# A change to a kernel

A Trainium2 kernel in Tile. Each change is traced through the code before it is run; then its result is given, and at the end why.

## The inputs

From the reference program:

~~~python
D_MODEL = 1024
BATCH = 1
SEQ = 512
DEPTH = 1
DEC_BATCH = 8
DEC_SEQ = 1
PAST_LEN = 4096
PAGE_SIZE = 128
RW_HEAD = 64
RW_HEADS = D_MODEL // RW_HEAD
D_RW = RW_HEADS * RW_HEAD
R_DECAY = 64
R_AAA = 64
R_GATE = 128
GN_EPS = 64e-5
D_LRU = D_MODEL
LRU_BLOCKS = 16
LRU_BS = D_LRU // LRU_BLOCKS
CONV_W = 4
LRU_C = 8.0
N_MEM = 256
XA_HEADS = 4
XA_HEAD = D_MODEL // XA_HEADS
D_FF = 4 * D_MODEL
ALPHA = (2 * DEPTH) ** 0.25
BETA = (8 * DEPTH) ** -0.25
LN_EPS = 1e-5
C_R = 0
C_K = C_R + D_RW
C_V = C_K + D_RW
C_W = C_V + D_RW
C_A = C_W + R_DECAY
C_G = C_A + R_AAA
N_SHIFT = C_G + R_GATE
C_U = N_SHIFT
C_Y = C_U + D_LRU
C_GATE = C_Y + D_LRU
N_IN = C_GATE + 2 * D_MODEL
kernel_name = 'rwkv7_rglru_gated_hybrid_step'
~~~

The reference program's inputs, by name, type and shape:

~~~text
x_prompt: float32 [1, 512, 1024]
x_sample: float32 [8, 1, 1024]
mem_prompt: float32 [1, 256, 1024]
cache_mem_k: float32 [1, 8, 256, 4, 256]
cache_mem_v: float32 [1, 8, 256, 4, 256]
state_rwkv: float32 [1, 8, 16, 64, 64]
state_rwkv_shift: float32 [1, 8, 3328]
state_lru_h: float32 [1, 8, 1024]
state_lru_conv: float32 [1, 8, 3, 1024]
w_in: float32 [1, 1024, 7424]
mu_shift: float32 [1, 3328]
rw_w0: float32 [1, 1024]
rw_w2: float32 [1, 64, 1024]
rw_a0: float32 [1, 1024]
rw_a2: float32 [1, 64, 1024]
rw_g2: float32 [1, 128, 1024]
rw_k_k: float32 [1, 16, 64]
rw_k_a: float32 [1, 16, 64]
rw_r_k: float32 [1, 16, 64]
rw_lnx_g: float32 [1, 16, 64]
rw_lnx_b: float32 [1, 16, 64]
rw_proj: float32 [1, 1024, 1024]
lru_conv_w: float32 [1, 4, 1024]
lru_conv_b: float32 [1, 1024]
lru_wa: float32 [1, 16, 64, 64]
lru_ba: float32 [1, 1024]
lru_wx: float32 [1, 16, 64, 64]
lru_bx: float32 [1, 1024]
lru_lambda: float32 [1, 1024]
lru_proj: float32 [1, 1024, 1024]
mix_gate_b: float32 [1, 2, 1024]
w_out_mix: float32 [1, 1024, 1024]
ln1_g: float32 [1, 1024]
ln1_b: float32 [1, 1024]
xa_wq: float32 [1, 1024, 1024]
xa_wk: float32 [1, 1024, 1024]
xa_wv: float32 [1, 1024, 1024]
xa_wo: float32 [1, 1024, 1024]
ln2_g: float32 [1, 1024]
ln2_b: float32 [1, 1024]
mlp_up: float32 [1, 1024, 4096]
mlp_down: float32 [1, 4096, 1024]
ln3_g: float32 [1, 1024]
ln3_b: float32 [1, 1024]
~~~

## The kernel

This version passes the check below. Parts that the changes do not touch are left out, as marked.

~~~python
from contextlib import ExitStack, contextmanager
import math
import concourse.bass as bass
import concourse.tile as tile
from concourse import mybir
from concourse.masks import make_identity
F32 = mybir.dt.float32
F32R = mybir.dt.float32r
AF = mybir.ActivationFunctionType
OP = mybir.AluOpType
AX = mybir.AxisListType
PSUM = bass.MemoryType.PSUM
DRAM = bass.MemoryType.DRAM
D = 1024
KT = D // 128
S = 512
NB = 8
T = S + NB
HA, HB = 256, 264
C = 64
NC_ = S // C
NSH = 3328
N_MEM = 256
XH = 4
XD = 256
ALPHA = 2.0 ** 0.25
LN_EPS = 1e-5
GN_EPS = 64e-5
KAPPA = -0.5 * math.exp(-0.5)
GC = math.sqrt(0.044715)
GS = math.sqrt(2.0 / math.pi)
def build(tc, d, dbg=None):
    nc = tc.nc
    ACT, DVE, POOL, SP = nc.scalar, nc.vector, nc.gpsimd, nc.sync
    class PE:
        pinned = False
        @staticmethod
        def matmul(*a, **k):
            r = nc.tensor.matmul(*a, **k)
            return tc.keep_in_program_order(r) if PE.pinned else r
        @staticmethod
        def transpose(*a, **k):
            r = nc.tensor.transpose(*a, **k)
            return tc.keep_in_program_order(r) if PE.pinned else r
    @contextmanager
    def pinned():
        PE.pinned = True
        yield
        PE.pinned = False
    root = ExitStack()
    const = root.enter_context(tc.tile_pool(name="const", bufs=1))
    ps_mm = root.enter_context(tc.tile_pool(name="ps_mm", bufs=2, space=PSUM))
    ps_1 = root.enter_context(tc.tile_pool(name="ps_1", bufs=2, space=PSUM))
    ps_c = root.enter_context(tc.tile_pool(name="ps_c", bufs=1, space=PSUM))
    dram = root.enter_context(tc.tile_pool(name="dram", bufs=1, space=DRAM))
    wraw = root.enter_context(tc.tile_pool(name="wraw", bufs=2))
    wsp = root.enter_context(tc.tile_pool(name="wsp", bufs=3))
    def mmps():
        return ps_mm.tile([128, 2, 512], F32, tag="mm", name="mm")
    def ps1():
        return ps_1.tile([128, 512], F32, tag="ps", name="ps")
    def psc(s):
        return ps_c.tile([128, 512], F32, tag=f"ch{s}", name="ch")
    nr4 = [0]
    def ps4():
        nr4[0] += 1
        return ps1() if nr4[0] % 2 else psc(nr4[0] // 2 % 2)
    raws = [wraw]
    def split_w(src, shape, pool):
        raws.append(raws.pop(0))
        raw = state.pop("early", None)
        if raw is None:
            raw = raws[-1].tile([128, *shape], F32, tag="wr", name="wr")
            SP.dma_start(out=raw, in_=src)
        h = pool.tile([128, *shape], F32R, tag="wh", name="wh")
        l = pool.tile([128, *shape], F32R, tag="wl", name="wl")
        a = ACT.copy(h, raw)
        if state["behind"]:
            tc.keep_in_program_order(a)
        DVE.tensor_tensor(l, raw, h.bitcast(F32), op=OP.subtract)
        return h, l
    side = {"n": 0, "chain": None, "every": 16, "queue": [], "qevery": 11}
    def beat():
        side["n"] += 1
        if side["chain"] and side["n"] % side["every"] == 0:
            if next(side["chain"], side) is side:
                side["chain"] = None
        if side["queue"] and side["n"] % side["qevery"] == side["qevery"] // 2:
            if next(side["queue"][0], side) is side:
                side["queue"].pop(0)
    def drain_to(g):
        while g in side["queue"]:
            for _ in side["queue"].pop(0):
                pass
    def drain(what="queue"):
        if what == "chain":
            for _ in side["chain"] or ():
                pass
            side["chain"] = None
        else:
            while side["queue"]:
                for _ in side["queue"].pop(0):
                    pass
    def mm3(out, w, x, ks, sl, first=True, last=True):
        (wh, wl), (xh, xl) = w, x
        n = 0
        for kw, kx in ks:
            for a, b in ((wh, xh), (wh, xl), (wl, xh)):
                PE.matmul(out, a[:, kw], b[:, kx, sl], start=first and n == 0, stop=last and n == 3 * len(ks) - 1)
                n += 1
                beat()
    KK = [(k, k) for k in range(KT)]
    HT = T // 2
    def mm_full(w, x, na=HA, ks=KK, wsl=None):
        p = mmps()
        if wsl is not None:
            w = (w[0][:, :, wsl], w[1][:, :, wsl])
        mm3(p[:, 0, 0:na], w, x, ks, slice(0, na))
        mm3(p[:, 1, 0:T - na], w, x, ks, slice(na, T))
        return p
    AHEAD = 2
    units = []
    state = {"prep": 0, "run": 0, "later": [], "x": None, "half": 0, "behind": False}
    def unit(src, fn, shape=(KT, 128), extra=0):
        units.append([src, fn, shape, extra, None])
    def wunit(name, c0, fn, extra=0):
        unit(d[name][0][:, c0:c0 + 128].rearrange("(k p) n -> p k n", p=128), fn, extra=extra)
    def prep(n):
        while state["prep"] < min(n, len(units)):
            u = units[state["prep"]]
            u[4] = split_w(u[0], u[2], state["x"][u[3] - 1] if u[3] else wsp)
            state["prep"] += 1
    def later(f, n=1):
        state["later"].append((state["run"] + n, f))
    def flush(all_=True):
        due = [f for n, f in state["later"] if all_ or n <= state["run"]]
        state["later"] = [] if all_ else [e for e in state["later"] if e[0] > state["run"]]
        for f in due:
            f()
    def adv(n=1):
        for _ in range(n):
            i = state["run"]
            if i >= len(units):
                return
            prep(i + 1 + AHEAD)
            u = units[i]
            state["run"] += 1
            u[1](u[4])
            u[4] = None
            flush(False)
    def halves(*items):
        base = state["run"]
        for it in items:
            if isinstance(it, tuple):
                u = units[base + it[0]]
                prep(base + it[0] + 1)
                u[1](u[4], it[1])
                if it[1]:
                    u[4] = None
                    state["run"] += 1
            elif isinstance(it, int):
                state["behind"] = True
                prep(base + it)
                state["behind"] = False
            else:
                it()
    def hs(half, *ks):
        return [(k, half) for k in ks]
    HS = (slice(0, HA), slice(HA, T))
    def halfps():
        n = state["half"]
# ... lines 172 to 175 left out
    def prod(w, x, half, epi, ks=None, wsl=slice(0, 128)):
        ks = ks or KK
        if half is None:
            p = mm_full(w, x, HT, ks, wsl)
            epi(lambda t: v2(t), p[:, :, 0:HT])
        else:
            cs = HS[half]
# ... lines 183 to 189 left out
    xp = root.enter_context(tc.tile_pool(name="xp", bufs=1))
    xH = xp.tile([128, KT, T], F32R, name="xH")
    xL = xp.tile([128, KT, T], F32R, name="xL")
    X = (xH, xL)
    LR = root.enter_context(tc.tile_pool(name="LR", bufs=1))
    A = ExitStack()
    wk = A.enter_context(tc.tile_pool(name="wk", bufs=1))
# ... lines 197 to 223 left out
    for g in range(ng):
        if g % 4 == 0:
            sg = LR.tile([128, T], F32, tag="ti" if g else "tr", name="sg")
# ... lines 227 to 268 left out
    for j in range(KT):
# ... lines 270 to 272 left out
        ACT.copy(xH[:, j, 0:S], p)
        DVE.tensor_tensor(xL[:, j, 0:S], p, xH[:, j, 0:S].bitcast(F32), op=OP.subtract)
        if j == 1:
# ... lines 276 to 279 left out
            ACT.copy(xH[:, :, S:T], pv)
            DVE.tensor_tensor(xL[:, :, S:T], pv, xH[:, :, S:T].bitcast(F32), op=OP.subtract)
# ... lines 282 to 300 left out
    hba, hbx, hgb, c4, c4h = dpar("hba", 8), dpar("hbx", 8), dpar("hgb", 16), dpar("c4", 8), dpar("c4h", 8)
# ... lines 302 to 311 left out
    SR = wk.tile([128, KT, NB], F32, name="SR")
    SI = wk.tile([128, KT, NB], F32, name="SI")
# ... lines 314 to 318 left out
    def late_params():
        for g in range(1, ng):
            par_rows(g)
        DVE.tensor_scalar(hba, par("lru_ba", 0, 8), 0.5, None, op0=OP.mult)
        DVE.tensor_scalar(hbx, par("lru_bx", 0, 8), 0.5, None, op0=OP.mult)
        DVE.tensor_scalar(hgb, par("gate_b", 0, 16), 0.5, None, op0=OP.mult)
        lam = par("lru_lambda", 0, 8)
        sp = LR.tile([128, T], F32, tag="a0", name="sp")
        t = [sp[:, 8 * i:8 * i + 8] for i in range(6)]
        DVE.tensor_scalar(t[0], lam, -1.0, None, op0=OP.mult)
        DVE.tensor_tensor(t[1], t[0], lam, op=OP.min)
        DVE.tensor_scalar(t[0], t[0], 0.0, None, op0=OP.max)
        ACT.activation(t[2], t[1], AF.Exp)
        DVE.tensor_scalar(t[3], t[2], 2.0, None, op0=OP.add)
        DVE.reciprocal(t[4], t[3])
        DVE.tensor_tensor(t[2], t[2], t[4], op=OP.mult)
        DVE.tensor_tensor(t[3], t[2], t[2], op=OP.mult)
# ... lines 336 to 339 left out
        DVE.tensor_tensor(t[4], t[4], t[2], op=OP.mult)
        DVE.scalar_tensor_tensor(t[5], t[4], 2.0, t[0], op0=OP.mult, op1=OP.add)
        DVE.tensor_scalar(c4, t[5], -4.0, None, op0=OP.mult)
        DVE.tensor_scalar(c4h, t[5], 2.0, None, op0=OP.mult)
    wk2 = A.enter_context(tc.tile_pool(name="wk2", bufs=1, reuse_waits="tile"))
    EO = A.enter_context(tc.tile_pool(name="EO", bufs=2, reuse_waits="tile"))
    E = A.enter_context(tc.tile_pool(name="E", bufs=1, reuse_waits="tile"))
    Cs = ExitStack()
    Cp = Cs.enter_context(tc.tile_pool(name="Cp", bufs=1, side="right"))
# ... lines 349 to 377 left out
    def shifted(p, tile_i, out):
        m = mst[nshift[0] % 2]
        nshift[0] += 1
        ACT.activation(v2(m[:, 1:S + 1]), p[:, :, 0:HA], AF.Identity, scale=par("mu_shift", tile_i))
        ACT.copy(SP9[:, tile_i, :], p[:, 1, HA - 1:HB])
        DVE.scalar_tensor_tensor(v2(out), p[:, :, 0:HA], omu[:, tile_i:tile_i + 1], v2(m[:, 0:S]),
                                 op0=OP.mult, op1=OP.add)
    def sample_shift(out, t0, n):
        prev = PT[:, off["shift"]:off["shift"] + 208].rearrange("p (b t) -> p t b", b=NB)[:, t0:t0 + n, :]
        cur = SP9[:, t0:t0 + n, 1:9]
        mu = par("mu_shift", t0, n).unsqueeze(2).to_broadcast([128, n, NB])
        DVE.tensor_tensor(out, prev, cur, op=OP.subtract)
        DVE.tensor_tensor(out, out, mu, op=OP.mult)
        DVE.tensor_tensor(out, out, cur, op=OP.add)
    def et(tag, bufs=None, pool=None):
        if pool is LR:
            return LR.tile([128, T], F32, tag=tag, name=tag)[:, 0:S]
        return (pool or E).tile([128, S], F32, tag=tag, name=tag, bufs=bufs)
    def ch(ap):
        return ap.rearrange("p (c t) -> p c t", t=C)
    pair = {}
    def u_code(ti):
        cd = cd2 if ti == 25 else LR.tile([128, T], F32, tag="ya", name="cd1")
        def run(w):
            if ti == 24:
                p = mmps()
                for k in range(KT):
                    for b, sl in enumerate(HS):
                        mm3(p[:, b, 0:sl.stop - sl.start], w, X, [(k, k)], sl, first=k == 0, last=k == KT - 1)
            else:
                p = mm_full(w, X)
            shifted(p, ti, cd[:, 0:S])
            code(slice(0, S))
            def samples():
                sample_shift(cd[:, S:T].unsqueeze(1), ti, 1)
                code(slice(S, T))
            later(samples, 5)
        def code(cs):
            if ti == 24:
                ACT.activation(cd[0:64, cs], cd[0:64, cs], AF.Tanh)
                ACT.copy(cdH[:, cs], cd[:, cs])
                DVE.tensor_tensor(cdL[:, cs], cd[:, cs], cdH[:, cs].bitcast(F32), op=OP.subtract)
            else:
                ACT.activation(cd2[:, cs], cd2[:, cs], AF.Tanh, scale=0.5)
                DVE.tensor_scalar(cd2[:, cs], cd2[:, cs], 0.5, 0.5, op0=OP.mult, op1=OP.add)
        wunit("w_in", ti * 128, run)
    def u_rkv(q, j):
        def run(w):
            s, nm = j % 2, "rkv"[q]
            o = et(nm + str(s))
            shifted(mm_full(w, X), q * KT + j, o)
            pair.setdefault(j, {})[nm] = o
        wunit("w_in", q * D + j * 128, run)
    def u_W(J):
        for q, s in ((1, 0), (1, 1), (0, 0), (2, 0), (0, 1), (2, 1)):
            u_rkv(q, 2 * J + s)
    lru = {}
    def u_L(i):
        def run_y(w):
            p = mm_full(w, X)
            ya, yb = et("ya", pool=LR), et("yb", pool=LR)
            ACT.copy(v2(yb), p[:, :, 0:HA])
            ACT.copy(SY[:, i, :], p[:, 1, HA:HB])
            ACT.activation(ya, yb, AF.Square, scale=GC)
            DVE.scalar_tensor_tensor(ya, ya, 1.0, yb, op0=OP.add, op1=OP.mult)
            ACT.activation(ya, ya, AF.Tanh, scale=GS)
            DVE.scalar_tensor_tensor(ya, ya, 1.0, yb, op0=OP.add, op1=OP.mult)
            lru[i] = ya
        wunit("w_in", NSH + D + i * 128, run_y)
        def run_u(w):
            ya = lru.pop(i)
            p = mm_full(w, X)
            ut, bd = ut_[i % 2], bdw[i % 2]
            for n, nm in enumerate(("lru_wa", "lru_wx")):
                for h in range(2):
                    hs = slice(64 * h, 64 * h + 64)
                    SP.dma_start(out=bd[hs, n, hs], in_=d[nm][0, 2 * i + h])
            xt_ = LR.tile([128, T], F32, tag="xc", name="xc")
            xc = xt_[:, 0:S]
            ACT.copy(v2(ut[:, 3:S + 3]), p[:, :, 0:HA])
            ACT.activation(v2(xc), p[:, :, 0:HA], AF.Identity, scale=par("conv_w", 24 + i),
                           bias=par("lru_conv_b", i))
            ACT.copy(SU[:, i, :], p[:, 1, HA:HB])
            POOL.tensor_copy(COUT[:, 0, :, i], ut[:, S:S + 3])
            DVE.tensor_scalar(xt_[:, S:T], SU[:, i, :], par("conv_w", 24 + i), par("lru_conv_b", i),
                              op0=OP.mult, op1=OP.add)
            for jj in range(3):
                cw = par("conv_w", 8 * jj + i)
                DVE.scalar_tensor_tensor(xc, ut[:, jj:jj + S], cw, xc, op0=OP.mult, op1=OP.add)
                DVE.scalar_tensor_tensor(xt_[:, S:T], CB[:, :, jj, i], cw, xt_[:, S:T], op0=OP.mult, op1=OP.add)
            POOL.tensor_copy(SX[:, i, :], xt_[:, S:T])
            def gates():
                tr, ti = et("tr", pool=LR), et("ti", pool=LR)
                for n, (o, so, bb) in enumerate(((tr, SR, hba), (ti, SI, hbx))):
                    p = mmps()
                    PE.matmul(p[:, 0, 0:HA], bd[:, n, :], xt_[:, 0:HA], start=True, stop=True)
                    PE.matmul(p[:, 1, 0:HB], bd[:, n, :], xt_[:, HA:T], start=True, stop=True)
                    ACT.activation(v2(o), p[:, :, 0:HA], AF.Tanh, scale=0.5, bias=bb[:, i:i + 1])
                    ACT.activation(so[:, i, :], p[:, 1, HA:HB], AF.Tanh, scale=0.5, bias=bb[:, i:i + 1])
                    yield
                DVE.scalar_tensor_tensor(xc, ti, 1.0, xc, op0=OP.add, op1=OP.mult)
                a0 = et("a0", pool=LR)
                ACT.activation(a0, tr, AF.Exp, scale=c4[:, i:i + 1], bias=c4[:, i:i + 1])
                ACT.activation(tr, tr, AF.Tanh, scale=c4h[:, i:i + 1], bias=c4h[:, i:i + 1])
                yield
                DVE.scalar_tensor_tensor(tr, a0, 1.0, tr, op0=OP.add, op1=OP.mult)
                DVE.tensor_scalar(a0, tr, -1.0, 1.0, op0=OP.mult, op1=OP.add)
                DVE.scalar_tensor_tensor(tr, a0, 1.0, tr, op0=OP.add, op1=OP.mult)
                yield
                ACT.activation(tr, tr, AF.Ln, bias=tiny)
                ACT.activation(tr, tr, AF.Exp, scale=0.5)
                DVE.scalar_tensor_tensor(xc, xc, 0.5, tr, op0=OP.mult, op1=OP.mult)
                DVE.tensor_tensor_scan(ti, a0, xc, 0.0, op0=OP.mult, op1=OP.add)
                yield
                POOL.tensor_copy(HOUT[:, 0, i:i + 1], ti[:, S - 1:S])
                DVE.scalar_tensor_tensor(ya, ya, 0.5, ti, op0=OP.mult, op1=OP.mult)
                POOL.dma_start(out=lin_d[i], in_=ya)
            later(lambda: side["queue"].append(gates()))
        wunit("w_in", NSH + i * 128, run_u)
    def u_G(i):
        def run(w):
            p = mm_full(w, X)
            t = EO.tile([128, T], F32, tag="gt", name="gt", bufs=1)
            ACT.activation(t[:, 0:HA], p[:, 0, 0:HA], AF.Tanh, scale=0.5, bias=hgb[:, i:i + 1])
            ACT.activation(t[:, HA:T], p[:, 1, 0:HB], AF.Tanh, scale=0.5, bias=hgb[:, i:i + 1])
            POOL.dma_start(out=gat_d[i], in_=t)
        wunit("w_in", NSH + 2 * D + i * 128, run)
    def low(n):
        p = mmps()
        for o, cs in ((p[:, 0, 0:HA], HS[0]), (p[:, 1, 0:HB], HS[1])):
            for i, (a, b) in enumerate(((0, cdH), (0, cdL), (1, cdH))):
                PE.matmul(o, wz[:, n, a], b[:, cs], start=i == 0, stop=i == 2)
        return p
    def stage_E1(J):
        Q = [pair[2 * J], pair[2 * J + 1]]
        for s, q in enumerate(Q):
            j = 2 * J + s
            js = slice(j * 128, (j + 1) * 128)
            wa2 = EO.tile([128, 128], F32, tag="wa2", name="wa2", bufs=1)
            SP.dma_start(out=wa2[0:64], in_=d["rw_w2"][0][:, js])
            SP.dma_start(out=wa2[64:128], in_=d["rw_a2"][0][:, js])
            for n in range(2):
                r = slice(64 * n, 64 * n + 64)
                ACT.copy(wz[r, n, 0], wa2[r])
                DVE.tensor_tensor(wz[r, n, 1], wa2[r], wz[r, n, 0].bitcast(F32), op=OP.subtract)
            kk, sq = et("kk", bufs=2), et("sq", bufs=2)
            ACT.activation(sq, q["k"], AF.Square, scale=par("rw_k_k", j))
            pn = ps1()
            PE.matmul(pn, bd1, sq, start=True, stop=True)
            yield
            DVE.tensor_scalar(sq, pn, 1e-24, None, op0=OP.max)
            s1, ic = et("s1", bufs=2), et("ic", bufs=2)
            for o, n, hb in ((s1, 0, hw0), (ic, 1, ha0)):
                p = low(n)
                ACT.activation(v2(o), p[:, :, 0:HA], AF.Tanh, bias=hb[:, j:j + 1], scale=0.5)
                ACT.activation(SLW[:, n, j, :], p[:, 1, HA:HB], AF.Tanh, bias=hb[:, j:j + 1], scale=0.5)
                yield
            DVE.tensor_scalar(s1, s1, 1.0, None, op0=OP.add)
            DVE.tensor_scalar(ic, ic, 0.5, 0.5, op0=OP.mult, op1=OP.add)
            DVE.tensor_tensor_scan(s1, smask, s1, 0.0, op0=OP.mult, op1=OP.add)
            ACT.activation(kk, q["k"], AF.Identity, scale=par("rw_k_k", j))
            yield
            q.update(kk=kk, sq=sq, s1=s1, ic=ic)
        for q in Q:
            ACT.activation(q["sq"], q["sq"], AF.Ln, scale=65536.0)
        for s, q in enumerate(Q):
            yield
            ACT.activation(q["sq"], q["sq"], AF.Exp, scale=-0.5)
            ACT.activation(pst_[s][:, :, 1:C + 1], ch(q["s1"]), AF.Exp, scale=KAPPA)
            ACT.activation(q["s1"], q["s1"], AF.Exp, scale=-KAPPA)
    def stage_E2(j):
        q = pair[j]
        k, kk, sq, s1, ic = (q[n] for n in ("k", "kk", "sq", "s1", "ic"))
        bk = E.tile([128, NC_, 2, C], F32, tag="bk", name="bk")
        kp = et("kp")
        q.update(bk=bk, kp=kp)
        DVE.tensor_scalar(kp, ic, par("rw_k_a", j), oka[:, j:j + 1], op0=OP.mult, op1=OP.add)
        DVE.tensor_tensor(kp, kp, k, op=OP.mult)
        yield
        DVE.tensor_tensor(bk[:, :, 1, :], ch(kp), ch(s1), op=OP.mult)
        DVE.scalar_tensor_tensor(kk, sq, 256.0, kk, op0=OP.mult, op1=OP.mult)
        yield
        DVE.tensor_tensor(ic, kk, ic, op=OP.mult)
# ... lines 561 to 572 left out
    def stage_C1(j):
# ... lines 574 to 613 left out
        PE.matmul(p, bd1, kp, start=True, stop=True)
        bv = et("bv", pool=EO)
        DVE.tensor_tensor(bv, p, v, op=OP.mult)
        q.update(SC=SC, BK=BK, UV=UV, bv=bv)
    def stage_C2(J, fill):
# ... lines 619 to 622 left out
        for b in range(2):
            sl = slice(32 * b, 32 * b + 32)
            DVE.transpose(out=Am[sl], in_=SC[sl, :, sl].rearrange("p h t -> p t h"))
# ... lines 626 to 636 left out
        DVE.transpose(out=T1.rearrange("p h c -> p c h"), in_=Tm[0:32].rearrange("p i c -> p c i"))
        for b in range(2):
            sl = slice(32 * b, 32 * b + 32)
            DVE.transpose(out=SC[sl, :, sl].rearrange("p h i -> p i h"), in_=Tm[sl])
# ... lines 641 to 657 left out
    def stage_chain(J):
# ... lines 659 to 664 left out
            Q[s]["g2"] = EO.tile([128, 128], F32, tag="g2", name="g2")
# ... lines 666 to 670 left out
        for c in range(NC_):
            hc = [16 * s + 2 * c for s in range(2)]
            if So[0] is not None:
                for s in range(2):
                    PE.matmul(PX[H2[s], 0:128], Q[s]["ar"][:, c, 0, :], So[s], start=True, stop=False)
            for h in range(2):
                for s in range(2):
                    PE.matmul(PX[H2[s], H2[h]], Q[s]["SC"][:, hc[s] + h, 0:64], Q[s]["UV"][:, c, H2[h]],
                              start=So[s] is None, stop=So[s] is None or h == 1)
# ... lines 680 to 695 left out
            for s in range(2):
                cs = slice(128 + 64 * s, 192 + 64 * s)
                for h in range(2):
                    hs = H2[h]
                    if So[s] is None:
# ... lines 701 to 704 left out
            for s in range(2):
                q = Q[s]
                cs = slice(128 + 64 * s, 192 + 64 * s)
                for h in range(2):
                    PE.matmul(PU[H2[h], cs], q["UV"][:, c, H2[h]], q["SC"][:, hc[s] + h, 64:128],
                              start=True, stop=So[s] is None)
                if So[s] is not None:
# ... lines 712 to 716 left out
        for s in range(2):
# ... lines 718 to 723 left out
            so = Cp.tile([128, 64], F32, tag="so", name="so")
            for h in range(2):
                ACT.copy(so[H2[h], :], p[H2[h], H2[h]])
            SP.dma_start(out=d["p_rw"][0, 0, 2 * j:2 * j + 2].rearrange("h v k -> (h v) k"), in_=so)
            pair[j]["pg"] = (PX, PU)[s]
    def stage_GN(J, hl=None):
        Q = [pair[2 * J], pair[2 * J + 1]]
        sqs = []
        for s, q in enumerate(Q):
# ... lines 733 to 736 left out
            DVE.tensor_tensor(y, y, p, op=OP.subtract)
            sqs.append(et("a0", pool=LR) if s else et("v0") if J == 3 else
# ... lines 739 to 741 left out
        for s, q in enumerate(Q):
# ... lines 743 to 745 left out
        for s, q in enumerate(Q):
            ACT.activation(sqs[s], sqs[s], AF.Exp, scale=-0.5)
        yield
        for s, q in enumerate(Q):
# ... lines 750 to 756 left out
            if hl is None:
                POOL.dma_start(out=yrw_d[j], in_=y)
            else:
                ACT.copy(hl[0][:, j, 0:S], y)
                DVE.tensor_tensor(hl[1][:, j, 0:S], y, hl[0][:, j, 0:S].bitcast(F32), op=OP.subtract)
# ... lines 762 to 764 left out
    def slot(t, i, n=1):
        return t[:, 64 * i:64 * (i + n)].rearrange("p (j b) -> p j b", b=NB)
    def sample_lru():
        z = LR.tile([128, T], F32, tag="xc", name="sl")
        yb, t1, t2, t3 = (slot(z, i) for i in range(4))
        tc.keep_in_program_order(ACT.activation(t1, SY, AF.Square, scale=GC))
        DVE.scalar_tensor_tensor(t1, t1, 1.0, SY, op0=OP.add, op1=OP.mult)
        tc.keep_in_program_order(ACT.activation(t1, t1, AF.Tanh, scale=GS))
        DVE.scalar_tensor_tensor(yb, t1, 1.0, SY, op0=OP.add, op1=OP.mult)
        DVE.scalar_tensor_tensor(t1, SR, 1.0, bc(c4), op0=OP.add, op1=OP.mult)
        tc.keep_in_program_order(ACT.activation(t2, t1, AF.Exp))
        tc.keep_in_program_order(ACT.activation(t1, t1, AF.Tanh, scale=-0.5))
        DVE.scalar_tensor_tensor(t1, t2, 1.0, t1, op0=OP.add, op1=OP.mult)
        DVE.tensor_scalar(t2, t1, -1.0, 1.0, op0=OP.mult, op1=OP.add)
        DVE.scalar_tensor_tensor(t1, t2, 1.0, t1, op0=OP.add, op1=OP.mult)
        tc.keep_in_program_order(ACT.activation(t1, t1, AF.Ln, bias=tiny))
        tc.keep_in_program_order(ACT.activation(t1, t1, AF.Exp, scale=0.5))
        DVE.scalar_tensor_tensor(t3, SI, 1.0, SX, op0=OP.add, op1=OP.mult)
        DVE.scalar_tensor_tensor(t3, t3, 0.5, t1, op0=OP.mult, op1=OP.mult)
        h0 = par("h0", 0, 64).rearrange("p (b t) -> p t b", b=NB)
        DVE.tensor_tensor(t2, t2, h0, op=OP.mult)
        DVE.tensor_tensor(t2, t2, t3, op=OP.add)
        DVE.scalar_tensor_tensor(lin_s, yb, 0.5, t2, op0=OP.mult, op1=OP.mult)
# ... lines 788 to 793 left out
    def sample_vectors():
# ... lines 795 to 807 left out
        DVE.tensor_tensor(sq, kk0, kk0, op=OP.mult)
# ... lines 809 to 814 left out
        DVE.scalar_tensor_tensor(kk0, sq, 256.0, kk0, op0=OP.mult, op1=OP.mult)
        DVE.tensor_scalar(vsv(0), kk0, -1.0, None, op0=OP.mult)
        DVE.tensor_tensor(vsv(2), kk0, icl, op=OP.mult)
        DVE.tensor_tensor(icl, icl, bc(par("rw_k_a", 0, 8)), op=OP.mult)
        DVE.tensor_tensor(icl, icl, bc(oka), op=OP.add)
        DVE.tensor_tensor(kp, icl, ks_, op=OP.mult)
# ... lines 821 to 823 left out
        DVE.tensor_tensor(kp, kp, rs, op=OP.mult)
# ... lines 825 to 836 left out
        SV = LR.tile([128, T], F32, tag="xc", name="SV")[:, 0:384].rearrange("p (q n) -> p q n", q=6)
        SP.dma_start(out=SV, in_=sv_d.rearrange("q r (h n) -> (r h) q n", h=2))
        sr.update(SV=SV, sa=m1[:, 448:512], sb=m1[:, 0:64], dots=m1[:, 64:66], bvs=bvs, sq=sq, kp=kp)
    def sample_rank1():
        SV = sr["SV"]
        t = LR.tile([128, T], F32, tag="a0", name="srk")
# ... lines 843 to 845 left out
    def sample_step(i):
# ... lines 847 to 850 left out
        St = rows(LR.tile([128, T], F32, tag=("tr", "ti", "a0")[i % 3], name="st"))
# ... lines 852 to 884 left out
    def sample_rows():
# ... lines 886 to 891 left out
        for g in range(2):
            ytk = LR.tile([128, T], F32, tag="tr" if g else "ti", name="ytk")[0:NB, 0:512]
            POOL.dma_start(out=ytk, in_=yv[:, 512 * g:512 * g + 512])
            sr["ytk"].append(ytk)
    def sample_feat():
        p = ps1()
        for g, ytk in enumerate(sr["ytk"]):
# ... lines 899 to 903 left out
    def sample_norm(hl):
# ... lines 905 to 907 left out
        DVE.tensor_tensor(sq, sq, p[:, 0:64].rearrange("p (j b) -> p j b", b=NB), op=OP.subtract)
# ... lines 909 to 913 left out
        DVE.tensor_tensor(sq, sq, kp, op=OP.mult)
# ... lines 915 to 919 left out
        DVE.tensor_tensor(hl[1][:, :, S:T], sq, hl[0][:, :, S:T].bitcast(F32), op=OP.subtract)
    def state_outs():
# ... lines 922 to 928 left out
        for g in range(5):
            n = min(128, 522 - g * 128)
            if g % 4 == 0:
                p = ps1()
                t = LR.tile([128, T], F32, tag="tr" if g else "ti", name="ot")
# ... lines 934 to 948 left out
    def lin_load(k):
        t = LR.tile([128, T], F32, tag=("tr", "ti", "a0", "ya", "yb")[k % 5], name="rw")[:, 0:S]
        POOL.dma_start(out=t, in_=lin_d[k])
        lin[k] = t
    def lin_split(k):
        t = lin.pop(k)
        pin_(ACT.copy(xH[:, k, 0:S], t))
        pin_(DVE.tensor_tensor(xL[:, k, 0:S], t, xH[:, k, 0:S].bitcast(F32), op=OP.subtract))
        if k + 5 < KT:
            lin_load(k + 5)
    def lin_samples():
        pin_(ACT.copy(xH[:, :, S:T], lin_s))
        pin_(DVE.tensor_tensor(xL[:, :, S:T], lin_s, xH[:, :, S:T].bitcast(F32), op=OP.subtract))
    def u_lru(i):
        def run(w):
            t = LR.tile([128, T], F32, tag="ya" if i % 2 else "yb", name="gl")
# ... lines 965 to 979 left out
    def mem_rows():
        mem["h"], mem["l"] = [], []
        for k in range(0, KT, 2):
# ... lines 983 to 991 left out
            DVE.tensor_tensor(l, p, h.bitcast(F32), op=OP.subtract)
# ... lines 993 to 1058 left out
    for i in range(KT):
        t = LR.tile([128, T], F32, tag="ya" if i % 2 else "yb", name="xf")
        POOL.tensor_tensor(t, xH[:, i, :].bitcast(F32), xL[:, i, :].bitcast(F32), op=OP.add)
        POOL.dma_start(out=x_d[i], in_=t)
    queue = side["queue"].append
    queue(stage_E1(0))
    adv(4)
    queue(stage_E2(0))
    for J in range(4):
        e3 = stage_E3(2 * J)
        queue(e3)
# ... lines 1070 to 1072 left out
        queue(stage_E2(2 * J + 1))
        e3 = stage_E3(2 * J + 1)
        queue(e3)
# ... lines 1076 to 1078 left out
        if J < 3:
            stage_C2(J, {i: adv for i in FILL[J]})
            side["chain"] = stage_chain(J)
            side["every"] = (16, 16, 13)[J]
            queue(stage_E1(J + 1))
# ... lines 1084 to 1086 left out
            queue(stage_E2(2 * J + 2))
            adv((2, 4, 4)[J])
            drain("chain")
            drain()
            queue(stage_GN(J))
# ... lines 1092 to 1111 left out
    side["every"] = 15
    side["chain"] = stage_chain(3)
# ... lines 1114 to 1116 left out
    drain("chain")
# ... lines 1118 to 1122 left out
    act2 = R.enter_context(tc.tile_pool(name="act2", bufs=1, reuse_waits="tile", side="right"))
# ... lines 1124 to 1126 left out
    for i in range(6):
        t = LR.tile([128, T], F32, tag="ya" if i % 2 else "yb", name="rw")[:, 0:S]
        POOL.dma_start(out=t, in_=yrw_d[i])
        ACT.copy(hl2[:, i, 0:S], t)
        DVE.tensor_tensor(hl3[:, i, 0:S], t, hl2[:, i, 0:S].bitcast(F32), op=OP.subtract)
    side["queue"].append(stage_GN(3, Y))
# ... lines 1133 to 1158 left out
    at = B1.enter_context(tc.tile_pool(name="at", bufs=2, reuse_waits="tile", side="right"))
    def u_rw(i):
        def run(w, half=None):
            t = LR.tile([128, T], F32, tag="tr" if i % 2 else "ti", name="gt")
            m = LR.tile([128, T], F32, tag="a0" if i % 2 else "xc", name="m1")
            POOL.dma_start(out=t, in_=gat_d[i])
            POOL.dma_start(out=m, in_=m1_d[i])
            def epi(v, p):
                DVE.scalar_tensor_tensor(v(t), v(t), 1.0, p, op0=OP.add, op1=OP.mult)
                DVE.tensor_tensor(t, t, m, op=OP.add)
                ACT.activation(xH[:, i, :], t, AF.Identity, scale=0.5)
                DVE.scalar_tensor_tensor(xL[:, i, :], t, 0.5, xH[:, i, :].bitcast(F32),
                                         op0=OP.mult, op1=OP.subtract)
            prod(w, Y, half, epi)
        wunit("rw_proj", i * 128, run)
    def u_mix(i):
        def run(w, half=None):
            t = LR.tile([128, T], F32, tag="ya" if i % 2 else "yb", name="xr")
            cs = slice(0, T) if half is None else HS[half]
# ... lines 1178 to 1190 left out
    def wo_begin(*n):
        for i in n:
# ... lines 1193 to 1196 left out
            begun[i] = begun["t"][i % 2][:, i // 2, 0:HA]
            mm3(begun[i], u[4], X, KK[:4], HS[0], last=False)
    def u_wo(i):
        def run(w, half=None):
# ... lines 1201 to 1204 left out
            if half == 0 and i in begun:
                p = begun.pop(i)
                mm3(p, w, X, KK[4:], HS[0], first=False)
                epi(lambda t: t[:, HS[0]], p)
# ... lines 1209 to 1223 left out
        DVE.bn_aggr(out=mv[0:n, 0:2], in_=st[0:n])
# ... lines 1225 to 1228 left out
    def ln_tok(z, t0, n, par_):
        pp, mv = ln_stats(z, t0, n)
        xn = []
        for h in range(2):
            t = LR.tile([128, T], F32, tag=(("tr", "ti"), ("a0", "xc"))[par_][h], name="xn")[:, 0:512]
# ... lines 1234 to 1245 left out
    def ln_samples(z):
# ... lines 1247 to 1251 left out
        DVE.bn_stats(out=st, in_=p[0:64, 0:128])
        mv = lnp.tile([64, 6], F32, tag="smv", name="smv", bufs=1)
        DVE.bn_aggr(out=mv[:, 0:2], in_=st)
        yield
        PE.matmul(p[0:64, 128:129], avg, mv[:, 0:1], start=True, stop=True)
        DVE.tensor_tensor(mv[:, 2:3], mv[:, 0:1], p[0:64, 128:129], op=OP.subtract)
# ... lines 1258 to 1264 left out
        DVE.tensor_scalar(t, p[0:64, 0:128], mv[:, 0:1], mv[:, 5:6], op0=OP.subtract, op1=OP.mult)
        yield
        return t
    def ln_feat(z, gn, bn, half, name):
# ... lines 1269 to 1271 left out
        xn = [ln_tok(z, t0, 128, a) for a, t0 in enumerate(grp)]
        cs = slice(grp[0], grp[0] + 256)
        for j in range(0, KT, 2):
# ... lines 1275 to 1289 left out
            POOL.tensor_tensor(l[:, j:j + 2, cs], xo, h[:, j:j + 2, cs].bitcast(F32), op=OP.subtract)
    def ln_samples_feat(z, gn, bn):
# ... lines 1292 to 1298 left out
        DVE.tensor_tensor(o, o, bc(b), op=OP.add)
        ACT.copy(h[:, :, S:T], o)
        DVE.tensor_tensor(l[:, :, S:T], o, h[:, :, S:T].bitcast(F32), op=OP.subtract)
# ... lines 1302 to 1348 left out
    def sample_values(h):
# ... lines 1350 to 1369 left out
        for k in range(2):
# ... lines 1371 to 1373 left out
            DVE.tensor_tensor(oL[:, 2 * h + k, S:T].rearrange("p (g j) -> p g j", g=2), pv, oh.bitcast(F32),
                              op=OP.subtract)
    def prompt_attention(h):
        eT = []
        pt = [psc(0), psc(1)]
        for t in range(4):
# ... lines 1380 to 1383 left out
            e = LR.tile([128, T], F32, tag="ya" if t % 2 else "yb", name="e")[:, 0:N_MEM]
# ... lines 1385 to 1387 left out
        for m in range(2):
            t = LR.tile([128, T], F32, tag=(("tr", "ti"), ("a0", "xc"))[h % 2][m], name="eT")[:, 0:S]
            ACT.copy(t, pt[m])
            eT.append(t)
        for k in range(2):
# ... lines 1393 to 1397 left out
            DVE.tensor_tensor(oL[:, j, 0:S], p, oH[:, j, 0:S].bitcast(F32), op=OP.subtract)
    z3 = q
    NF = 8
    def u_up(f, i):
        def run(w, half=None):
            hd = X[f % 2]
            r = LR.tile([128, T], F32, tag="ya" if i % 2 else "yb", name="r")
            def epi(v, p):
# ... lines 1406 to 1408 left out
                DVE.tensor_tensor(v(hd[:, 4 + i, :]), v(r), v(hd[:, i, :].bitcast(F32)), op=OP.subtract)
# ... lines 1410 to 1418 left out
            ring.append((p.tile([128, KT, 128], F32R, tag="wh", name="wh"),
                         p.tile([128, KT, 128], F32R, tag="wl", name="wl")))
# ... lines 1421 to 1430 left out
            raw = raw.tile([128, *shape], F32, tag="wr", name="wr")
# ... lines 1432 to 1440 left out
    def need(n):
        while cut[0] < min(n, len(blocks), cap[0]):
# ... lines 1443 to 1447 left out
            pin(DVE.tensor_tensor(l, src, h.bitcast(F32), op=OP.subtract))
# ... lines 1449 to 1452 left out
    def mm3b(out, n, x, xk, sl, first=True, last=True):
        need(n + 1 + LEAD)
        mm3(out, slot(n), x, [(k, xk + k) for k in range(4)], sl, first, last)
    T0, T1 = slice(0, HT), slice(HT, T)
    npair = [0]
    def u_pair(f, ip):
        c0 = f * 512 + ip * 256
        n0_ = len(blocks)
        def load():
# ... lines 1462 to 1464 left out
            s1, s2, s3, s4 = (LR.tile([128, T], F32, tag=tg, name="ws")[:, 0:512].rearrange("p (k n) -> p k n", k=4)
                              for tg in ("tr", "ti", "a0", "xc"))
            POOL.tensor_tensor(s1, a21, a22, op=OP.add)
            POOL.tensor_tensor(s2, s1, a11, op=OP.subtract)
            POOL.tensor_tensor(s3, a11, a21, op=OP.subtract)
            POOL.tensor_tensor(s4, a12, s2, op=OP.subtract)
# ... lines 1471 to 1474 left out
        def run():
# ... lines 1476 to 1478 left out
            ya, yb = (LR.tile([128, T], F32, tag=tg, name="r").rearrange("p (h n) -> p h n", h=2) for tg in ("ya", "yb"))
            p1, u2, w5, r = ya[:, 0], ya[:, 1], yb[:, 0], yb[:, 1]
            TT = slice(0, HT)
            def out(v, i, sl):
                h, l = hd[:, 2 * ip + i, sl], hd[:, 4 + 2 * ip + i, sl]
                DVE.scalar_tensor_tensor(v, v, 0.0, v, op0=OP.max, op1=OP.mult)
                ACT.copy(h, v)
                POOL.tensor_tensor(l, v, h.bitcast(F32), op=OP.subtract)
# ... lines 1487 to 1515 left out
    def y_sums(z):
# ... lines 1517 to 1520 left out
        ra, rb = ([LR.tile([128, T], F32, tag=tg, name="ts").rearrange("p (k n) -> p k n", k=2) for tg in tags]
                  for tags in (("tr", "a0"), ("ti", "xc")))
        def cut_(i, r):
            for (lo, hi), e in zip(ks, r):
                pin(ACT.copy(TH[:, i, lo], e))
                pin(DVE.tensor_tensor(TL[:, i, lo], e, TH[:, i, lo].bitcast(F32), op=OP.subtract))
        def diff(o, m, n):
            for k, e in enumerate(o):
                pin(DVE.tensor_tensor(e, m(k), n(k), op=OP.subtract))
# ... lines 1530 to 1545 left out
    def u_up2(f, i):
# ... lines 1547 to 1554 left out
        def run(mid=None):
            hd = X[f % 2]
            r = v2(LR.tile([128, T], F32, tag="ya" if i % 2 else "yb", name="r"))
            pm = mmps()
            for h, sl in enumerate((T0, T1)):
                for a in range(2):
                    mm3b(pm[:, h, 0:HT], n0_ + a, Y, 4 * a, sl, first=a == 0, last=a == 1)
# ... lines 1562 to 1567 left out
            DVE.tensor_tensor(v2(hd[:, 4 + i, :]), r, v2(hd[:, i, :].bitcast(F32)), op=OP.subtract)
# ... lines 1569 to 1688 left out
    def ln_out(half):
# ... lines 1690 to 1695 left out
        for i, t0 in enumerate((256 * half, 256 * half + 128)):
            last = half and i
            pp, mv = ln_stats(z3, t0, n, last)
            for h in range(2):
                hs = slice(512 * h, 512 * h + 512)
                t = LR.tile([128, T], F32, tag=(("tr", "ti"), ("a0", "xc"))[i % 2][h], name="xn")[:, 0:512]
# ... lines 1702 to 1705 left out
                else:
                    DVE.scalar_tensor_tensor(t[0:n], pp[h][0:n], mv[0:n, 0:1], gb[0][0:n, hs],
                                             op0=OP.subtract, op1=OP.mult)
# ... lines 1709 to 1729 left out
def kernel(**inputs):
# ... lines 1731 to 1739 left out
    for i, (name, shape) in enumerate(_OUTS):
# ... lines 1741 to 1745 left out
~~~

## The check

Each version is built for the chip and then run in the instruction-level simulator with its race detector on. The run must end, and the outputs must be finite and agree with the reference within bounds. A version can fail by a data race, a semaphore race, a deadlock, NaN or inf, wrong values, a read of memory that it has not written, or a refusal by the build. The simulator fills memory that was never written with NaN and refuses most reads of bytes that still belong to an earlier tile. Tile gives a tile its slot at its first write; tiles of one tag take their slots in the order in which the code first writes them, while other ready work may be reordered; a deadlock over slots is found when the kernel is built.

## Change 1, to the kernel above

~~~diff
--- before.py
+++ after.py
@@ -467,11 +467,22 @@
                 DVE.scalar_tensor_tensor(xt_[:, S:T], CB[:, :, jj, i], cw, xt_[:, S:T], op0=OP.mult, op1=OP.add)
             POOL.tensor_copy(SX[:, i, :], xt_[:, S:T])
             def gates():
-                tr, ti = et("tr", pool=LR), et("ti", pool=LR)
-                for n, (o, so, bb) in enumerate(((tr, SR, hba), (ti, SI, hbx))):
+                gh = LR.tile([128, T], F32R, tag="a0", name="xH")
+                gl_ = LR.tile([128, T], F32R, tag="yb", name="xL")
+                bs = LR.tile([128, T], F32R, tag="ti", name="bdH")[:, 0:512].rearrange("p (a n m) -> p a n m", a=2, n=2)
+                ACT.copy(bs[:, 0], bd)
+                DVE.tensor_tensor(bs[:, 1], bd, bs[:, 0].bitcast(F32), op=OP.subtract)
+                ACT.copy(gh, xt_)
+                DVE.tensor_tensor(gl_, xt_, gh.bitcast(F32), op=OP.subtract)
+                tr, ti = et("tr", pool=LR), None
+                for n, (so, bb) in enumerate(((SR, hba), (SI, hbx))):
                     p = mmps()
-                    PE.matmul(p[:, 0, 0:HA], bd[:, n, :], xt_[:, 0:HA], start=True, stop=True)
-                    PE.matmul(p[:, 1, 0:HB], bd[:, n, :], xt_[:, HA:T], start=True, stop=True)
+                    for b, sl in enumerate(HS):
+                        for m, (w_, x_) in enumerate(((bs[:, 0], gh), (bs[:, 0], gl_), (bs[:, 1], gh))):
+                            PE.matmul(p[:, b, 0:sl.stop - sl.start], w_[:, n, :], x_[:, sl], start=m == 0, stop=m == 2)
+                    if n:
+                        ti = et("ti", pool=LR)
+                    o = ti if n else tr
                     ACT.activation(v2(o), p[:, :, 0:HA], AF.Tanh, scale=0.5, bias=bb[:, i:i + 1])
                     ACT.activation(so[:, i, :], p[:, 1, HA:HB], AF.Tanh, scale=0.5, bias=bb[:, i:i + 1])
                     yield
~~~

### Trace

1. The hunk, line by line, all inside `gates()` of `u_L`.
 - Three tiles are added at the head: `gh` (F32R [128,520], LR tag "a0"), `gl_` (F32R, tag "yb"), and `bs` (F32R, tag "ti", first 512 columns seen as [128,2,2,128]).
 - Two ACT copies and two DVE subtractions fill them from `bd` and `xt_`.
 - `tr` stays at the head; `ti` becomes None and is taken in the trip n=1.
 - Each plain F32 matmul becomes three F32R matmuls into the same PSUM range, with start at m=0 and stop at m=2.
 - `o` is chosen per trip; the two activations are unchanged.

2. Shapes. `bd` is written as `bd[hs, n, hs]` with hs up to 128 and n in 0..1, and the old matmul used `bd[:, n, :]` as a 128-column operand, so it is [128,2,128]. The view divides 512 = 2·2·128, so `bs[:, 0]` and `bs[:, 1]` are each [128,2,128], matching `bd`. `w_[:, n, :]` is [128,128]. For b=0, `sl` is 0:256 and the output 256 wide; for b=1 it is 256:520, and 264 columns equal HB. Each fits one 512-word bank of the `mm` tile. The shapes agree.

3. Are the operands written before being read? `bs[:,0]`, `bs[:,1]`, `gh` and `gl_` are each written whole by the four new instructions, ahead of every matmul in program order. Their source `xt_` has columns 0:512 written through `xc` by `ACT.activation(v2(xc), ...)` and 512:520 by `DVE.tensor_scalar(xt_[:, S:T], ...)`, both in `run_u` before `gates` is queued. The zero off-diagonal blocks of `bd` come from lines left out, but the old matmul read those same 128 columns. Nothing unwritten is newly read; columns 512:520 of the "ti" slot are not in the view.

4. Legality. The pattern ACT copy to F32R, then DVE subtract against `.bitcast(F32)` into F32R, is the one in `split_w`. All operands are in SBUF, starting at partition 0, with 4-byte elements at 4-byte offsets. Both matmul operands are F32R, as in `mm3`. Lengths 256 and 264 are those `mm_full` already uses. LR tiles keep 520·4 = 2080 bytes, so no slot grows.

5. PSUM accumulation. Are two groups open in one bank? `p[:,0]` and `p[:,1]` are separate 2 KiB banks. The three matmuls to `p[:,0]` run start, middle, stop, and `PE.matmul` contains no `beat()`, so no generator enters between them. The Trainium skill states that a matmul with `first_mm` clears the bits over its whole bank and quadrants; here it clears only its own bank. An outer unit's open accumulation sits in another `mm` tile, hence in other banks.

6. Tag "ti" within one gates run, bufs=1. First tile `bs`: written at the head, read by six matmuls at n=0 and six at n=1. Second tile `ti`: first written by the n=1 activation, which reads `p` after those last matmuls. Could that write wait on something behind it? The release of `bs` needs only the ACT write, the DVE subtraction (which reads and writes it) and the twelve matmuls, none of which depends on `ti`. No cycle. At n=0, `o` is `tr`, so `None` is never used.

7. Tag "a0" within one run. `gh` is last read by the n=1 matmuls. The later `a0 = et("a0", pool=LR)` is first written by the Exp after the second yield, which needs `tr`. No reader of `gh` follows it. `xc` is overwritten in place at that stage; the new readers of `xt_` are the copy and subtraction at the head, so the tracked dependency orders them.

8. Tag "yb" across units is the new exposure. For i=0: `run_y` writes yb(0), and its last reader is the second `ya` product in that same run, emitted before gates(0). Then `gl_`(0) takes the slot until the second step of gates. Could `run_y(1)` write yb(1) before gates(0) issues its matmuls, making the slot wait on later code? `run_y(1)` also takes `ya`, whose slot is held until `DVE.scalar_tensor_tensor(ya, ya, 0.5, ti, ...)` and the `lin_d` DMA at the end of gates(0). An order with `run_y(1)`'s writes before that point would already have cycled over `ya`. So in the passing order gates(0) is wholly emitted first, including beats inside `run_y(1)`'s own `mm_full`, which precedes its tile writes. The middle trip i=4 repeats this. For the last, i=7, the next printed users are `lin_load(0..4)`: k=0 takes "tr" and k=3 "ya", both already held by gates, before k=4 takes "yb".

9. Other users of "a0" and "ti" while gates is suspended. `stage_GN` takes "a0" but is in the same list, where `beat` advances only `side["queue"][0]`; it cannot interleave with gates. `late_params` takes "a0" and produces `hba`, `c4` and `c4h`, which gates needs, so it must come earlier. `sample_lru` reads the complete `SR` and `SI`, so it follows the gates. `stage_C1`, `stage_E3` and the chain have lines left out; their printed tiles come from EO and Cp. Nothing printed takes "a0" between the first and third gates steps.

10. Opening loop with tags "ya"/"yb" (`xf`): written by POOL, stored by DMA, no further reader, and emitted before the `u_L` units. It closes by release.

11. Double buffering of `bd`. `bdw[i % 2]` is refilled by `run_u(i+2)`. The old PE readers of `bd` become an ACT and a DVE reader emitted at the first gates step, earlier than before, so the following DMA write has tracked, earlier-finishing readers.

12. Values. The products kept are hi·hi, hi·lo and lo·hi in the right pairing: (`bs[:,0]`,`gh`), (`bs[:,0]`,`gl_`), (`bs[:,1]`,`gh`). Only lo·lo is dropped, as in `mm3` for the main projections. The gate tanh should stay close to its former value.

13. Forecast. No fault was met on the printed lines. The riskiest new access is `gl_` in the "yb" slot, held between generator steps; it is closed by the `ya` tile, which forces gates(i) ahead of `run_y(i+1)`. What remains is a hidden "a0" user in the left-out lines, which would appear as a slot deadlock. The version is expected to pass.

Verdict before the run: it passes the check (chance of passing: 86 in 100).

### Result

The version deadlocked.

~~~text
DeadlockException: Deadlock detected!
Tile g2_3818 (needed by I-3819, InstDMACopy from kernel.py::677) is waiting for a slot of tag 'g2' (without tag= or offset=, a tile's tag is its name) of pool 'EO' (bufs=2); all of that tag's slots are held by g2_2150, g2_2152.
Tile ya_1146 (needed by I-1150, InstActivation from kernel.py::441) is waiting for a slot of tag 'ya' (without tag= or offset=, a tile's tag is its name) of pool 'LR' (bufs=1); all of that tag's slots are held by ya_966.
Tile mm_1194 (needed by I-1195, InstMatmult from kernel.py::39) is waiting for a slot of tag 'mm' (without tag= or offset=, a tile's tag is its name) of pool 'ps_mm' (bufs=2); all of that tag's slots are held by mm_1160, mm_1174.
Tile xL_1167 (needed by I-1172, InstTensorTensor from kernel.py::476) is waiting for a slot of tag 'yb' of pool 'LR' (bufs=1); all of that tag's slots are held by yb_1147.
Tile wa2_3779 (needed by I-3780, InstDMACopy from kernel.py::528) is waiting for a slot of tag 'wa2' (without tag= or offset=, a tile's tag is its name) of pool 'EO' (bufs=1); all of that tag's slots are held by wa2_2257.
Tile xc_1247 (needed by I-1249, InstActivation from kernel.py::458) is waiting for a slot of tag 'xc' (without tag= or offset=, a tile's tag is its name) of pool 'LR' (bufs=1); all of that tag's slots are held by xc_1072.
Tile wh_1394 (needed by I-1396, InstTensorCopy from kernel.py::77) is waiting for a slot of tag 'wh' (without tag= or offset=, a tile's tag is its name) of pool 'wsp' (bufs=3); all of that tag's slots are held by wh_1087, wh_1156, wh_1262.
Tile wr_1631 (needed by I-1632, InstDMACopy from kernel.py::74) is waiting for a slot of tag 'wr' (without tag= or offset=, a tile's tag is its name) of pool 'wraw' (bufs=2); all of that tag's slots are held by wr_1392, wr_1570.
Tile UV_4778 (needed by I-4779, InstMemset from kernel.py::609) is waiting for a slot of tag 'UV0' of pool 'Cp' (bufs=1); all of that tag's slots are held by UV_3122.
[cut]
~~~

## Trying a fix

The cut message shows xL_1167, the `gl_` tile first written at line 476, waiting for yb_1147. That tile, copied in the next `run_y`, is released only after the Square at line 441 and the product reading it. Square writes ya_1146, which waits for ya_966; that is freed by the final product and DMA of the earlier `gates()`, which need `gl_`. Thus `tag="yb"` closes a cycle. Step 8 wrongly put all of `gates()` before that `run_y`; `later` queues it afterwards, and the old kernel passed because it needed no "yb". This repair holds both splits without "ya" or "yb". "tr" and "ti" receive outputs and "xc" holds `xt_`, leaving "a0": high and low of 260 columns fill its 520, rebuilt per half and gate.

~~~diff
--- before.py
+++ after.py
@@ -468,22 +468,23 @@
             POOL.tensor_copy(SX[:, i, :], xt_[:, S:T])
             def gates():
-                gh = LR.tile([128, T], F32R, tag="a0", name="xH")
-                gl_ = LR.tile([128, T], F32R, tag="yb", name="xL")
                 bs = LR.tile([128, T], F32R, tag="ti", name="bdH")[:, 0:512].rearrange("p (a n m) -> p a n m", a=2, n=2)
                 ACT.copy(bs[:, 0], bd)
                 DVE.tensor_tensor(bs[:, 1], bd, bs[:, 0].bitcast(F32), op=OP.subtract)
-                ACT.copy(gh, xt_)
-                DVE.tensor_tensor(gl_, xt_, gh.bitcast(F32), op=OP.subtract)
                 tr, ti = et("tr", pool=LR), None
                 for n, (so, bb) in enumerate(((SR, hba), (SI, hbx))):
                     p = mmps()
-                    for b, sl in enumerate(HS):
+                    for b, sl in enumerate((slice(0, HT), slice(HT, T))):
+                        xs = LR.tile([128, T], F32R, tag="a0", name="xs")
+                        gh, gl_ = xs[:, 0:HT], xs[:, HT:T]
+                        ACT.copy(gh, xt_[:, sl])
+                        DVE.tensor_tensor(gl_, xt_[:, sl], gh.bitcast(F32), op=OP.subtract)
                         for m, (w_, x_) in enumerate(((bs[:, 0], gh), (bs[:, 0], gl_), (bs[:, 1], gh))):
-                            PE.matmul(p[:, b, 0:sl.stop - sl.start], w_[:, n, :], x_[:, sl], start=m == 0, stop=m == 2)
+                            PE.matmul(p[:, b, 0:HT], w_[:, n, :], x_, start=m == 0, stop=m == 2)
                     if n:
                         ti = et("ti", pool=LR)
                     o = ti if n else tr
-                    ACT.activation(v2(o), p[:, :, 0:HA], AF.Tanh, scale=0.5, bias=bb[:, i:i + 1])
-                    ACT.activation(so[:, i, :], p[:, 1, HA:HB], AF.Tanh, scale=0.5, bias=bb[:, i:i + 1])
+                    ACT.activation(o[:, 0:HT], p[:, 0, 0:HT], AF.Tanh, scale=0.5, bias=bb[:, i:i + 1])
+                    ACT.activation(o[:, HT:S], p[:, 1, 0:S - HT], AF.Tanh, scale=0.5, bias=bb[:, i:i + 1])
+                    ACT.activation(so[:, i, :], p[:, 1, S - HT:HT], AF.Tanh, scale=0.5, bias=bb[:, i:i + 1])
                     yield
                 DVE.scalar_tensor_tensor(xc, ti, 1.0, xc, op0=OP.add, op1=OP.mult)
~~~

Of the LR tags, gates then take only "tr", "ti" and "a0", which no printed `run_y` or `run_u` epilogue holds, so the chain to ya_966 can finish. Each "a0" half tile is freed by its own three matmuls, and none survives a yield. Slot size and PSUM tile count stay as before. Outputs split at 260: 252 prompt columns and 8 samples fill the second bank. A left-out user of "a0" or "ti" remains the main risk. Chance of passing: 84 in 100.

The patched version passed the check.

The pass bears out the cycle through "yb" and cures the fault: both gates keep three F32R products, though the patched version was not run on a chip. Given up is one whole-width split of `xt_`; each gate now splits both halves again through one "a0" slot. One correction: "the product reading it" should be two, since both `ya` products after the Square read `yb`. Likewise "fill the second bank" says too much: 252 and 8 make 260 of the 512 F32 columns that the bank holds.

## Why change 1 failed

A tile holds its slot from its first write until its accessors are done, so a tile may not wait for a slot whose release depends on an instruction that needs that tile.

On a chip. The build stops while the instructions are being ordered, so no program exists and nothing reaches a chip.

The trace in hindsight. Step 8 went wrong. It named the right slot, then closed it with "An order with `run_y(1)`'s writes before that point would already have cycled over `ya`." A wait is not a cycle: without `gl_`, `gates(0)` needs no slot that the next `run_y` keeps while it waits for `ya`, so it finishes and frees `ya`. The conclusion "gates(0) is wholly emitted first" was inferred, not traced.

The printed scheduling code speaks against it. `adv` raises `state["run"]` before calling the unit, `later` adds 1 more, and `flush(False)` comes after each unit's function. On that path `gates()` is queued only after the next unit has been emitted whole; where that unit is the next `run_y`, its "yb" tile comes first. The lines that fix the order of the units are left out; the message settles it by naming `yb_1147` as the holder that `xL_1167` waits for.

Step 13 repeats the false closing line and looks for the remaining risk in an unseen "a0" user. The patched version puts its split halves on "a0" and passes. Step 6's test, whether a slot wait depends on later code, was the right one but was not carried through both "ya" and "yb".

To carry over. When a deferred generator takes a new tile from a tag whose slots may all be held, find from the queueing code which units are emitted before it, and check whether one of them holds such a slot while waiting for a slot the generator frees. An existing wait on another tag does not prove emission order.
